# A change to a kernel

A Trainium2 kernel in Tile. Each change is traced through the code before it is run; then its result is given, and at the end why.

## The inputs

From the reference program:

~~~python
D_MODEL = 1024
BATCH = 1
SEQ = 128
DEPTH = 1
DEC_BATCH = 1
DEC_SEQ = 512
PAST_LEN = 256
GRID_W = 64
D_MIX = D_MODEL
D_RWKV = D_MIX // 2
HEAD_A = 64
N_HEADS_A = D_RWKV // HEAD_A
D_FNET = D_MIX // 4
N_FNET_GROUPS = 4
FNET_GW = D_FNET // N_FNET_GROUPS
D_POOL = D_MIX - D_RWKV - D_FNET
POOL_WINDOWS = (2, 4, 8, 16)
POOL_GW = D_POOL // len(POOL_WINDOWS)
DECAY_LORA = 64
AAA_LORA = 64
GATE_LORA = 128
N_DIR = 2
D_FF = 4 * D_MODEL
RMS_EPS = 1e-6
GN_EPS = 64e-5
R_OFF = 0
K_OFF = R_OFF + D_RWKV
V_OFF = K_OFF + D_RWKV
WD_OFF = V_OFF + D_RWKV
AD_OFF = WD_OFF + N_DIR * DECAY_LORA
GD_OFF = AD_OFF + N_DIR * AAA_LORA
SHIFT_END = GD_OFF + GATE_LORA
F_OFF = SHIFT_END
P_OFF = F_OFF + D_FNET
D_IN = P_OFF + D_POOL
kernel_name = "hybrid_rwkv7_fnet_pool_prefix_dit_step"
F32 = jnp.float32
_drawn_inputs = setup_inputs
def setup_inputs(seed: int = 0) -> dict:
    key = jax.random.key(seed)
    ks = jax.random.split(key, 32)
    nrm = lambda k, shape, s: jax.random.normal(k, shape, F32) * s
    D = D_MODEL
    return {
        "x_prompt": nrm(ks[0], (BATCH, SEQ, D), 1.0),
        "x_sample": nrm(ks[1], (DEC_BATCH, DEC_SEQ, D), 1.0),
        "state_wkv": nrm(ks[2], (DEC_BATCH, DEPTH, N_DIR, N_HEADS_A, HEAD_A, HEAD_A), 0.5),
        "c": nrm(ks[3], (DEC_BATCH, D), 1.0),
        "c_ctx": nrm(ks[4], (D,), 1.0),
        "w_ada": nrm(ks[5], (DEPTH, D, 6 * D), 0.5 * D ** -0.5),
        "b_ada": nrm(ks[6], (DEPTH, 6 * D), 0.02),
        "norm1_g": 1.0 + nrm(ks[7], (DEPTH, D), 0.05),
        "w_in": nrm(ks[8], (DEPTH, D, D_IN), D ** -0.5),
        "mu_shift": jax.random.uniform(ks[9], (DEPTH, SHIFT_END), F32),
        "w0": jax.random.uniform(ks[10], (DEPTH, N_DIR, D_RWKV), F32, -6.0, -1.0),
        "w_up": nrm(ks[11], (DEPTH, N_DIR, DECAY_LORA, D_RWKV), 0.1 * DECAY_LORA ** -0.5),
        "a0": nrm(ks[12], (DEPTH, N_DIR, D_RWKV), 0.1),
        "a_up": nrm(ks[13], (DEPTH, N_DIR, AAA_LORA, D_RWKV), 0.1 * AAA_LORA ** -0.5),
        "g_up": nrm(ks[14], (DEPTH, GATE_LORA, D_RWKV), GATE_LORA ** -0.5),
        "k_k": 0.85 + nrm(ks[15], (DEPTH, D_RWKV), 0.05),
        "k_a": 1.0 + nrm(ks[16], (DEPTH, D_RWKV), 0.05),
        "r_k": nrm(ks[17], (DEPTH, N_HEADS_A, HEAD_A), 0.1),
        "ln_x_w": 1.0 + nrm(ks[18], (DEPTH, D_RWKV), 0.05),
        "ln_x_b": nrm(ks[19], (DEPTH, D_RWKV), 0.02),
        "w_fnet": nrm(ks[20], (DEPTH, N_FNET_GROUPS, FNET_GW, FNET_GW), FNET_GW ** -0.5),
        "w_pool": nrm(ks[21], (DEPTH, len(POOL_WINDOWS), POOL_GW, POOL_GW), POOL_GW ** -0.5),
        "pool_scale": 1.0 + nrm(ks[22], (DEPTH, D_POOL), 0.05),
        "w_out": nrm(ks[23], (DEPTH, D_MIX, D), D_MIX ** -0.5),
        "norm2_g": 1.0 + nrm(ks[24], (DEPTH, D), 0.05),
        "w_ff1": nrm(ks[25], (DEPTH, D, D_FF), D ** -0.5),
        "w_ff2": nrm(ks[26], (DEPTH, D_FF, D), D_FF ** -0.5),
        "final_norm_g": 1.0 + nrm(ks[27], (D,), 0.05),
    }
def setup_inputs(seed=0):
    import zlib
    import numpy as np
    out = dict(_drawn_inputs(seed))
    spreads = {}
    factors = {'state_wkv': 6.341,
     'w_up': 6.604,
     'ln_x_w': 8.0,
     'ln_x_b': 48.388,
     'pool_scale': 8.0,
     'norm2_g': 4.065}
    for name, (base, spread) in spreads.items():
        noise = np.random.default_rng([zlib.crc32(name.encode()), seed]).standard_normal(out[name].shape)
        drawn = base * np.exp(spread * noise) if base else spread * noise
        out[name] = __import__('jax').numpy.asarray(drawn.astype(out[name].dtype))
    for name, factor in factors.items():
        out[name] = (out[name] * factor).astype(out[name].dtype)
    return out
~~~

## The kernel

This version passes the check below. Parts that the changes do not touch are left out, as marked.

~~~python
import itertools
import math
from contextlib import ExitStack
from types import SimpleNamespace
import numpy as np
import concourse.bass as bass
import concourse.bacc as bacc
import concourse.tile as tile
from concourse import mybir
from concourse.bass_utils import run_bass_kernel_spmd
F32 = mybir.dt.float32
F32R = mybir.dt.float32r
# ... lines 13 to 16 left out
P = 128
D = 1024
KB = 8
NP_ = 128
NS = 512
NT = NP_ + NS
# ... lines 23 to 41 left out
MI1 = (4,)
MI2 = (0, 3, 8)
MI3 = (0, 6, 8)
MI4 = (0, 0, 10)
MI5 = (0, 4, 8, 3)
MI6 = (0, 0, 0, 0, 3, 8)
MI7 = (0, 100)
MI8 = (102, 100, 100, 100, 100, 102, 0, 0)
MI9 = (104, 100, 0)
DN = 512
AH = 3
SLT = 1000000000
RD = 90.0
NB = 4
EWI = 0
EWO = 0
EPL = 1
EKD = 0
EPT = 0
ETA = 0
M1 = 0
# ... lines 63 to 71 left out
RB = 2
# ... lines 73 to 76 left out
GAP = 50.0
# ... lines 78 to 81 left out
GE = 200.0
SCHED = ("BL", "BP", "MR", "GAP", "DGAP", "EPS", "DN", "LA", "UG", "URG", "BE", "GE", "SLT", "NB", "BN", "PB")
STAGES = [{"BL": 500.0, "LA": 2, "BP": 6000.0, "GE": 100.0}, {"BE": 200.0, "MR": 0, "GE": 200.0}, {"BP": 4000.0, "NB": 4, "EPS": 50.0}, {"UG": 4}]
# ... lines 85 to 87 left out
WB = 3
NPAD = 1
FPO = 3
TA = 4
SR = 0.5
PR = 0.7
LA = 1
LT = 4
PW = 4
# ... lines 97 to 102 stand in the diff
ENGS = (mybir.EngineType.PE, mybir.EngineType.DVE, mybir.EngineType.Activation, mybir.EngineType.Pool)
LEVELS = (1, 2, 4, 8, 16, 32)
GROUPS = (((0, 1), (2, 3, 4, 5), (6, 7, 8, 9)), ((0, 1), (6, 7, 8, 9), (2, 3, 4, 5)))
PV = {}
_n = 0
for _name, _k in (("b_ada", 48), ("norm1_g", 8), ("mu_shift", 15), ("w0", 8), ("a0", 8), ("k_k", 4), ("k_a", 4),
                  ("r_k", 4), ("ln_x_w", 4), ("ln_x_b", 4), ("pool_scale", 2), ("norm2_g", 8)):
# ... lines 110 to 112 left out
def constants():
    f = np.float32
    c = {}
    c["ident"] = np.eye(P, dtype=f)
# ... lines 117 to 120 left out
    for i, m in enumerate(LEVELS):
        same = (s // (2 * m)) == (t // (2 * m))
# ... lines 123 to 152 left out
class Clock:
# ... lines 154 to 158 left out
    def __init__(self):
        self.free = dict.fromkeys("PVSGD", 0.0)
        self.done, self.used, self.slots = {}, {}, {}
        self.end = 0.0
# ... lines 163 to 177 left out
        if e == "V" and name in ("tensor_scalar", "scalar_tensor_tensor") and a[0].space != PSUM and len(a) < 4:
            return 68.0 + 0.52 * n
        if e == "G" and name != "tensor_tensor":
            return 160.0 + 0.83 * n
        return self.FIXED[e] + self.RATE[e] * n
    def tile(self, x):
        t = x.tensor
        n = t.name
        if n not in self.done:
            self.done[n] = self.used[n] = 0.0, "P"
            m = getattr(t, "tag_meta", None)
            if m is not None:
                q = self.slots.setdefault(t.cap_key, [])
                q.append(n)
                b = t.bufs or m.bufs
                if len(q) > b:
                    self.done[n] = self.used[q[-1 - b]]
        return n
    def note(self, e, name, out, a, k):
        rd = [self.tile(x) for x in list(a) + list(k.values()) if hasattr(x, "tensor")]
        outs = [self.tile(x) for x in (out, k.get("accum_out")) if x is not None]
        at = self.free["S" if e == "A" else e]
# ... lines 200 to 202 left out
        if e in "AD":
# ... lines 204 to 207 left out
            else:
                self.free["D"] = at + b / self.BW
# ... lines 210 to 215 left out
        if e not in "AD":
            self.end = max(self.end, t)
# ... lines 218 to 228 left out
class Task:
    def __init__(self, gen, clock, ready=0.0, **kw):
        self.gen, self.clock, self.ready, self.state = gen, clock, ready, None
        self.__dict__.update(kw)
    def step(self):
        c = self.clock
        c.end = self.ready
        self.state = next(self.gen, "end")
        self.ready = c.end + RD
        if isinstance(self.state, (int, float)):
            self.ready += self.state
        elif hasattr(self.state, "tensor"):
            self.ready = c.done[self.state.tensor.name][0] + RD
        return self.state != "end"
def build(nc, tc, T):
    es = ExitStack()
    DRAM = bass.MemoryType.DRAM
    clock = Clock()
    V = Timed(clock, "V", nc.vector)
    S = Timed(clock, "S", nc.scalar)
    G = Timed(clock, "G", nc.gpsimd)
    PE = Timed(clock, "P", nc.tensor)
    dma = Timed(clock, "D", nc.sync).dma_start
    mm = PE.matmul
    def pin(start):
        prev = {}
        for i in nc.cur_bb.bb.instructions[start:]:
            if i.engine in ENGS:
                if i.engine in prev:
                    tc.add_manual_dep(i, prev[i.engine], mybir.DependencyInfo(mybir.DependencyClass.NoSync, mybir.DependencyReason.DATA),
                                      reason="program order")
                prev[i.engine] = i.name
    cp = es.enter_context(tc.tile_pool(name="cp", bufs=1))
    wp = es.enter_context(tc.tile_pool(name="wp", bufs=WB))
    dp = es.enter_context(tc.tile_pool(name="dp", bufs=1, space=DRAM))
    psb = es.enter_context(tc.tile_pool(name="psb", bufs=8, space=PSUM))
    def pm():
        return psb.tile([P, 512], F32, tag="b", name="pb")
    ident = cp.tile([P, P], F32, name="ident")
    dma(ident[:], T["ident"])
    ccr = wp.tile([P, 4, P], F32, tag="raw", name="ccr", bufs=RB)[0:16, 0, :]
    dma(ccr, T["cc"])
    prr = wp.tile([P, 4, P], F32, tag="raw", name="prr", bufs=RB)[0:NPV, 0, :]
    dma(prr, T["params"])
    w_in = T["w_in"].rearrange("(kb p) n -> p kb n", p=P)
    w_out = T["w_out"].rearrange("(kb p) n -> p kb n", p=P)
    w_ff1 = T["w_ff1"].rearrange("(kb p) n -> p kb n", p=P)
    w_ff2 = T["w_ff2"].rearrange("(q kb p) n -> q p kb n", kb=KB, p=P)
    split_copy = [None]
    def order_after(i, before):
        tc.add_manual_dep(i, before.name, mybir.DependencyInfo(mybir.DependencyClass.NoSync, mybir.DependencyReason.DATA), reason="program order")
    def wsplit(src, c0, hf, lo_eng, raw=None, to=None):
        r = raw
        if r is None:
            r = wp.tile([P, 4, P], F32, tag="raw", name="raw", bufs=RB)
            dma(r[:], src[:, 4 * hf:4 * hf + 4, c0:c0 + P])
        hi, lo = to or [wp.tile([P, 4, P], F32R, tag=n, name=n) for n in ("whi", "wlo")]
        split_copy[0] = S.copy(hi[:], r[:]).ins
        lo_eng.tensor_tensor(lo[:], r[:], hi[:].bitcast(F32), op=ALU.subtract)
        return hi, lo
    def gemm_steps(pss, w, a, kb, first, last, extra=0):
        hi, lo = w
        ah, al = a
        k4 = kb % 4
        cols = (slice(0, HB), slice(HB, NT + extra))
        for h, cs in enumerate(cols):
            n = cs.stop - cs.start
            mm(pss[h][:, :n], hi[:, k4, :], ah[:, kb, cs], start=first, stop=False)
            yield
            mm(pss[h][:, :n], hi[:, k4, :], al[:, kb, cs], start=False, stop=False)
            yield
        for h, cs in enumerate(cols):
            mm(pss[h][:, :cs.stop - cs.start], lo[:, k4, :], ah[:, kb, cs], start=False, stop=last)
            if h == 0:
                yield
    def gemm_kb(*args):
        for _ in gemm_steps(*args):
            pass
    def gemm(src, c0, a, lo_eng, halves=(0, 1), extra=0):
        pss = [pm(), pm()]
        for n, hf in enumerate(halves):
            w = wsplit(src, c0, hf, lo_eng)
            for i in range(4):
                gemm_kb(pss, w, a, 4 * hf + i, n == 0 and i == 0, n == len(halves) - 1 and i == 3, extra)
        return pss
    prm = cp.tile([P, NPV], F32, name="prm")
    ps0 = pm()
    PE.transpose(ps0[:, 0:NPV], prr, ident[:NPV, :NPV])
    V.tensor_copy(prm[:], ps0[:, 0:NPV])
    ps0 = pm()
    PE.transpose(ps0[:, 0:16], ccr, ident[:16, :16])
# ... lines 320 to 324 left out
    sil = cp.tile([P, KB, 32], F32, name="sil")
# ... lines 326 to 334 left out
    def ada_steps(ks, slots, nk, ahead, queue=None):
        todo = [(k, h, k2) for k in ks for h in range(2) for k2 in range(KB // nk)]
        place = {}
        def load(n):
            if queue is None and n < len(todo):
                k, h, k2 = todo[n]
                pool, tag, bufs = slots[n % len(slots)]
                place[n] = pool.tile([P, nk, 512], F32, tag=tag, name="wa", bufs=bufs)
                c0 = k * D + 512 * h
                dma(place[n][:], T["w_ada"][nk * k2 * P:nk * (k2 + 1) * P, c0:c0 + 512].rearrange("(a p) n -> p a n", p=P))
        for n in range(ahead):
            load(n)
        for n, (k, h, k2) in enumerate(todo):
            load(n + ahead)
            r = place.pop(n) if queue is None else queue.pop(0)
            yield r[:]
            if k2 == 0:
                ps = pm()
            for i in range(nk):
                kb = nk * k2 + i
                q = 32 * (kb % 4)
                mm(ps[q:q + 32, :], sil[:, kb, :], r[:, i, :], start=(kb < 4), stop=(kb >= 4), tile_position=(0, q))
            if k2 < KB // nk - 1:
                continue
            asb = wp.tile([P, 512], F32, tag="raw", name="asb", bufs=RB)
            V.tensor_copy(asb[:], ps[:])
            yield
            ps2 = pm()
            for i in range(4):
                PE.transpose(ps2[:, i * P:(i + 1) * P], asb[:, i * P:(i + 1) * P], ident[:])
            ms = mod[:, 8 * k + 4 * h:8 * k + 4 * h + 4, :]
            V.tensor_reduce(ms, ps2[:].rearrange("p (n q c) -> p n c q", n=4, q=4)[:, :, 0:2, :], axis=mybir.AxisListType.X, op=ALU.add)
            V.tensor_tensor(ms, ms, pv("b_ada", 8 * k + 4 * h, 4).unsqueeze(2).broadcast_to([P, 4, 2]), op=ALU.add)
            yield
    def ada_load(pool, k, h, k2, tag):
        r = pool.tile([P, 2, 512], F32, tag=tag, name="wa")
        dma(r[:], T["w_ada"][2 * k2 * P:2 * (k2 + 1) * P, k * D + 512 * h:k * D + 512 * h + 512].rearrange("(a p) n -> p a n", p=P))
# ... lines 372 to 382 left out
    mcs = ExitStack()
    mc = mcs.enter_context(tc.tile_pool(name="mc", bufs=1))
# ... lines 385 to 398 left out
    acs = ExitStack()
    ap_ = acs.enter_context(tc.tile_pool(name="ap", bufs=1, side="right"))
    hh = ap_.tile([P, KB, NT + 2], F32R, name="hhi")
    hl = ap_.tile([P, KB, NT + 2], F32R, name="hlo")
    act1 = (hh, hl)
    pads = [ap_.tile([P, NT + 4], F32, name=f"pad{i}") for i in range(NPAD)]
    xin = [T["x_prompt"]] + [T["x_sample"][i * P:(i + 1) * P] for i in range(4)]
# ... lines 406 to 414 left out
    for q in range(2):
        G.tensor_copy(i2[HR[q]], ident[HR[q], HR[q]])
    V.tensor_copy(i16[:], i2[:])
    V.tensor_scalar(ik[:], i2[:], RS, None, op0=ALU.mult)
    for d in range(2):
        for x in XR[d]:
            for q in range(2):
                G.tensor_copy(x[HR[1 - q], q, :], ident[HR[1 - q], HR[1 - q]])
    fpd = [dp.tile([P, NT], F32, name=f"fpd{i}") for i in range(4)]
    ycd = [dp.tile([P, NT], F32, name=f"ycd{i}") for i in range(8)]
    ukd = [[dp.tile([P, NT], F32, name=f"ukd{j}{i}") for i in range(3)] for j in range(NJ)]
    npad = [0]
    def evac(pss, pp, o=0, b=None):
        for (to, ps, cs, i) in ((0, 0, slice(0, NP_), 0), (NP_, 0, slice(NP_, HB), 1), (HB, 1, slice(0, HB), 1)):
            to += 0 if o is None else (1 if to == 0 else 3)
            S.activation(pp[:, to:to + cs.stop - cs.start], pss[ps][:, cs], AF.Identity, bias=(bias(pss) if b is None else b)[:, i:i + 1])
    def bias(pss):
        if id(pss) not in biases:
            biases.clear()
            b = mp.tile([P, 2], F32, tag="bi", name="bi", bufs=2)
            S.copy(b[:], pss[1][:, HB:HB + 2])
# ... lines 436 to 446 left out
    def proj(pool, pss, mi, out, b=None):
        pp = padded(pool)
        evac(pss, pp, b=b)
        shift_a(mi, pp, out, V)
        shift_b(mi, pp, out, out)
    def padded(pool):
# ... lines 453 to 458 left out
        padset.append(padset.pop(0))
        return padset[-1]
    padset = []
    def cp(out, ps):
        n = math.prod(out.shape[1:])
        at = clock.done[ps.tensor.name][0] + 197.0
# ... lines 465 to 467 left out
        else:
            S.copy(out, ps)
# ... lines 470 to 477 left out
    def fnet(fp):
        dftc = fp.tile([P, P], F32, name="dftc")
        S.dma_start(dftc[:], T["dft_c"])
        dftp = fp.tile([P, 2 * P], F32, name="dftp")
        S.dma_start(dftp[:], T["dft_p"])
        wfn = fp.tile([P, 2, C], F32, name="wfn")
# ... lines 484 to 498 left out
        def load(t):
            dss.append(fp.tile([P, 2 * H1], F32, tag="ds", name="ds", bufs=2))
            S.dma_start(dss[-1][:], T["dft_s"][t * P:(t + 1) * P, :])
# ... lines 502 to 536 left out
    def pool_mix(fp):
# ... lines 538 to 549 left out
        for pb in range(2):
# ... lines 551 to 555 left out
            def doubling(shape, n, src, sl, tag):
                def new():
                    return fp.tile(shape, F32, tag=tag, name=tag, bufs=2)
# ... lines 559 to 564 left out
                lo, hi = 0, n + 2 * hw
                prev, w = cur, 1
                while w < wmax:
                    prev, cur = cur, new()
                    l, r = (1, 0) if w == 1 else (w // 2, w // 2)
                    lo, hi = lo + l, hi - r
# ... lines 571 to 597 left out
        ps = pm()
# ... lines 599 to 616 left out
    def first():
        with tc.tile_pool(name="pq", bufs=1) as pq:
# ... lines 619 to 621 left out
            xt, wa, ws = [], [], {}
            atags = [f"wa{i % 4}" for i in range(8)] + ["x1", "x2", "x3", "x4", "wa0", "wa1", "wa2", "wa3"]
            def wload(b, hf):
                ws[b, hf] = wp.tile([P, 4, P], F32, tag="raw", name="raw", bufs=RB) if b >= NRAW else pq.tile([P, 4, P], F32, name=f"w{b}{hf}") if b < 3 else w3[:, hf]
                dma(ws[b, hf][:], w_in[:, 4 * hf:4 * hf + 4, early[b][0]:early[b][0] + P])
            def load(n=4):
                for _ in range(n):
                    wa.append(ada_load(pq, *todo.pop(0), atags.pop(0)))
# ... lines 630 to 675 left out
            def turn(t):
# ... lines 677 to 697 left out
            def biasing():
# ... lines 699 to 708 left out
                asb = wp.tile([P, 512], F32, tag="raw", name="asb", bufs=RB)
# ... lines 710 to 737 left out
            order = [(0, 0), (1, 0), (2, 0), (0, 1), (1, 1), (2, 1), (3, 0), (3, 1), (4, 0), (4, 1)]
            def products(n, mid=iter(())):
# ... lines 740 to 742 left out
                for nb, nh in order[n + 1:n + 3]:
# ... lines 744 to 747 left out
                w = split.pop((b, hf))
                for i in range(4):
                    for _ in gemm_steps(banks[b], w, act1, 4 * hf + i, hf + i == 0, hf == 1 and i == 3, 2 if b >= NRAW else 0):
                        next(mid, None)
                for _ in mid:
                    pass
                if n == 9:
                    for _ in range(PRE):
                        step(gemms)
# ... lines 757 to 764 left out
                elif hf:
                    pps[b] = padded(pq)
                    for to, h, cs in ((1, 0, slice(0, NP_)), (NP_ + 3, 0, slice(NP_, HB)), (HB + 3, 1, slice(0, HB))):
                        S.copy(pps[b][:, to:to + cs.stop - cs.start], banks[b][h][:, cs])
# ... lines 769 to 771 left out
            for t in range(5):
# ... lines 773 to 776 left out
                turn(t)
# ... lines 778 to 798 left out
            dma(bones[:], T["bones"])
            dma(hsel[:], T["hsel"])
            dma(wup[:], T["w_up"])
            dma(aup[:], T["a_up"])
# ... lines 803 to 807 left out
            for _ in bsteps:
                pass
            dma(gup[:], T["g_up"])
            side.append(task(b))
    def begin(j, c=None):
        given = c is not None
        c = c if given else {}
        c.update(j=j, ydone=set(), kdone=set())
        for i, n in enumerate("krv" if not given else ""):
            c[n] = mp.tile([P, NT], F32, tag="u" + n, name=n, bufs=2)
            S.dma_start(c[n][:], ukd[j][i][:])
        for d in range(2):
            s = mp.tile([P, C], F32, tag="s0", name="s0", bufs=4)
            S.dma_start(s[:], T["state"][d, P * j:P * j + P, :])
# ... lines 822 to 829 left out
        rr = yield from rsq_bcast(sq, ALU.max, 1e-24, ALU.mult, 1.0)
        for cs, ps in rr:
# ... lines 832 to 837 left out
        c["at"] = clock.end + CAT
        ctx[j] = c
        for p0, np_ in ((0, 3), (3, 2)):
            ps = pm()
            for a in range(np_):
                PE.transpose(ps[:, a * P:(a + 1) * P], v[:, (p0 + a) * P:(p0 + a + 1) * P], ident[:])
            yield
            for i in range(2):
                S.copy(vt[HR[i], p0:p0 + np_].rearrange("p a h c -> p (a h c)"), ps[HR[1 - i], 0:np_ * P])
# ... lines 847 to 855 left out
                    V.memset(o[HR[1 - q], :, q, 3 * C:4 * C], 0.0)
                for b in bd:
                    G.memset(b[:], 0.0)
            fills.append(fill)
            r.append((o, bd))
        return r
# ... lines 862 to 868 stand in the diff
        return Task(gen, clock, clock.end if ready is None else ready, **kw)
    def step(q):
        t = q[0]
        if not t.step():
# ... lines 873 to 879 stand in the diff
        blocks.insert(GDP, (-1, 0, GD_OFF, 14))
        blocks[FPO:FPO] = [(None, i, (F_OFF, F_OFF + P, P_OFF, P_OFF + P)[i], None) for i in range(4)]
        loads = [(b[2], hf) for b in blocks for hf in range(2)]
        def load():
            if loads:
                c0, hf = loads.pop(0)
                return wsplit(w_in, c0, hf, G if EWI else V)
        w = load()
        for j, i, off, mi in blocks:
            pss = [pm(), pm()]
            for hf in range(2):
                for k4 in range(4):
                    if k4 == 1:
                        w2 = load()
                    for _ in gemm_steps(pss, w, act1, 4 * hf + k4, hf + k4 == 0, hf == 1 and k4 == 3, extra=2):
                        yield w[1]
                    if k4 != 3:
                        yield w[1]
                w = w2
                if hf == 0:
                    yield w[1]
            while aux:
                step(aux)
            u = sg if j == -1 else ap_.tile([P, NT], F32, tag="shq", name="shq", bufs=2)
            if j is None:
# ... lines 905 to 908 left out
            else:
# ... lines 910 to 912 left out
                def finish(j=j, i=i, mi=mi, pp=pp, u=u):
# ... lines 914 to 917 left out
                    if j == -1:
                        S.activation(sg[:], sg[:], AF.Tanh, scale=0.5)
                        V.tensor_scalar(sg[:], sg[:], 0.5, 0.5, op0=ALU.mult, op1=ALU.add)
                        late["sg"] = True
# ... lines 922 to 924 left out
                    if i == 2:
                        ready.add(j)
            aux.append(task(finish()))
            yield
    ready = {0}
# ... lines 930 to 939 left out
        def gtmp(tag, bufs=1):
# ... lines 941 to 945 left out
        ps = pm()
# ... lines 947 to 950 left out
        ps = pm()
# ... lines 952 to 974 left out
        S.activation(IP, L, AF.Exp, scale=-1.0)
# ... lines 976 to 1000 left out
    def group(c, d, g, pool, own, pc, AR, BK):
# ... lines 1002 to 1013 left out
        def v4(ps, wd, m=n):
# ... lines 1015 to 1029 left out
        ps = pm()
# ... lines 1031 to 1035 left out
        ps = pm()
# ... lines 1037 to 1049 left out
        ps = pm()
# ... lines 1051 to 1054 left out
        ps = pm()
# ... lines 1056 to 1090 left out
        ps = pm()
# ... lines 1092 to 1097 left out
        ps = pm()
# ... lines 1099 to 1103 left out
        ps = pm()
# ... lines 1105 to 1131 left out
        elif g == 1:
            ps = pm()
            for q in range(2):
                mm(ps[HR[q], 0:C], c[d]["s0"][HR[q], :], ident[HR[q], HR[q]], start=True, stop=True)
# ... lines 1136 to 1141 left out
        for ii, l in enumerate(range(n) if d == 0 else range(n - 1, -1, -1)):
# ... lines 1143 to 1154 left out
        if g == 0:
            x = c[d]["x"]
            ps = pm()
            for q in range(2):
                mm(ps[HR[q], 0:C], x[HR[q], q, :], ident[HR[q], HR[q]], start=True, stop=True)
            so = gtile([C], "so", bufs=1)
            S.copy(so[:], ps[:, 0:C])
            dma(T["out_state"][d, P * j:P * j + P, :], so[:])
        y = c["y"]
        if c0 not in c["ydone"]:
            c["ydone"].add(c0)
            S.copy(y[:, cs], psy[:, 0:w])
        else:
            V.tensor_tensor(y[:, cs], psy[:, 0:w], y[:, cs], op=ALU.add)
    def post(c):
        j, y = c["j"], c["y"]
        pss = mm2(bones[:], y)
        yield
        for cs, ps in pss:
# ... lines 1174 to 1180 left out
        pss = yield from rsq_bcast(sq, ALU.mult, 1.0 / C, ALU.add, 64e-5)
        for cs, ps in pss:
            V.scalar_tensor_tensor(y[:, cs], y[:, cs], pv("ln_x_w", j), ps, op0=ALU.mult, op1=ALU.mult)
        bo = tmp("sq")
        pss = mm2(bones[:], kds)
        yield
        for cs, ps in pss:
            V.tensor_tensor(bo[:, cs], ps, c["v"][:, cs], op=ALU.mult)
        V.scalar_tensor_tensor(y[:], y[:], pv("ln_x_b", j), bo, op0=ALU.add, op1=ALU.add)
        while "sg" not in late:
            yield
        pss = mm2(gup[:, P * j:P * j + P], sg)
        yield
        for cs, ps in pss:
            V.tensor_tensor(y[:, cs], ps, y[:, cs], op=ALU.mult)
        yield
        S.dma_start(ycd[j][:], y[:])
    def run_groups(todo):
        stages = [SimpleNamespace(**{**{k: globals()[k] for k in SCHED}, **x}) for x in STAGES]
# ... lines 1200 to 1207 left out
        turn = 0
        t0 = max(clock.free.values())
        clock.free = dict.fromkeys(clock.free, t0)
        def one_prep(j, g, d):
            tok = tokens.pop(0)
            out = []
            yield from prep(ctx[j], d, g, tok, out)
# ... lines 1215 to 1221 stand in the diff
            now = clock.free["P"]
            while todo and not preps and tokens and len(prepared) < q_.LA and todo[0][0] in ctx:
                j = todo[0][0]
                preps.append(task(one_prep(*todo.pop(0)), ctx[j]["at"]))
            for j in range(1, NJ):
                if j not in begun and j in ready and (j == 1 or j - 2 in done):
                    begun.add(j)
                    side.append(task(begin(j), now))
            while prepared and slots and len(active) < NW and "vt" in ctx[prepared[0][0]]:
                j, g, d, tok, ops, at = prepared.pop(0)
                sl = slots.pop(0)
# ... lines 1233 to 1239 stand in the diff
                now = clock.free["P"]
                busy = max(clock.free["V"], clock.free["S"])
                if preps and preps[0].ready <= now + q_.BE and busy <= now + (q_.BP if not prepared else q_.BL):
                    step(preps)
                    if not q_.PB:
                        break
                    continue
# ... lines 1247 to 1253 stand in the diff
                else:
                    break
            now = clock.free["P"]
            able = [a for n, a in enumerate(active) if not (a.state == "chain" and any(b.d == a.d for b in active[:n]))]
            for a in able:
                if a.state == "chain":
                    a.ready = max(a.ready, chained[a.d])
            ahead = sum(1 for x in todo if x[0] in ctx) + len(preps) + len(prepared)
            nxt = [x[0] for x in todo if x[0] not in ctx]
            was, late_g = late_g, bool(nxt) and nxt[0] not in ready and ahead <= q_.UG
            if late_g and not was:
                used = [0.0, 0.0]
            if gemms and (late_g and used[0] < q_.URG * used[1] or spent[0] < q_.MR * (now - t0)):
# ... lines 1267 to 1270 left out
                continue
            if not able:
                live = [q for q in queues if q]
                if live:
                    q = min(live, key=lambda q: max(q[0].ready, now))
                    step(q)
# ... lines 1277 to 1283 stand in the diff
                mm(pm()[:, 0:q_.DN], lm2[:, 0:P], lm2[:, 0:q_.DN], start=True, stop=True)
                if gap > 2 * q_.DGAP:
                    continue
            inner = a.state
            t = clock.free["P"]
            a.step()
            used[1] += clock.free["P"] - t
            if a.state == "chain":
                tokens.append(a.tok)
                slots.append(a.slot)
            if inner == "chain" or getattr(a, "inchain", False):
                a.inchain = True
                chained[a.d] = a.ready
            if a.state == "end":
                active.remove(a)
                left[a.j] -= 1
                if left[a.j] == 0:
                    def close(j=a.j):
                        yield from post(ctx[j])
                        done.add(j)
                    side.append(task(close()))
        while any(queues):
            for q in queues:
                if q:
                    step(q)
    done = set()
    gemms.append(task(in_rest()))
    tail[0] = gemms[0]
    first()
    def open_slots(pool, n, tag, ptok, ntok):
        slots.extend((pool, x) for x in make_sets(pool, n, tag))
        tokens.extend([ptok] * ntok)
    pA = mcs.enter_context(tc.tile_pool(name="pA", bufs=3))
    open_slots(pA, 3, "a", mcs.enter_context(tc.tile_pool(name="qA", bufs=TA)), TA)
    def side_pool(name, fn):
        with tc.tile_pool(name=name, bufs=1, side="right") as fp:
            yield from fn(fp)
    def gated(out, ps, h, k, b, in1):
        if h == 0:
            V.scalar_tensor_tensor(out[:, 0:NP_], ps[:, 0:NP_], mcol(k, b, 0), in1[:, 0:NP_], op0=ALU.mult, op1=ALU.add)
# ... lines 1324 to 1350 stand in the diff
                src = loads.pop(0)
                place.append(ra.tile([P, D], F32, tag="xq", name="xq", bufs=2))
# ... lines 1353 to 1359 stand in the diff
            yield
            (G if EPL else V).tensor_tensor(ml[:, kb, :], yc, mh[:, kb, :].bitcast(F32), op=ALU.subtract)
            yield
            load()
        for t in range(5):
            x = place.pop(0)
            yield x[:]
            for q in range(2):
                ps = pm()
                for i in range(4):
                    PE.transpose(ps[:, i * P:(i + 1) * P], x[:, (4 * q + i) * P:(4 * q + i + 1) * P], ident[:])
# ... lines 1371 to 1389 stand in the diff
    mcs.close()
    x1 = late["x1"]
    QW = 4 * HB
    es3 = ExitStack()
    fo = es3.enter_context(tc.tile_pool(name="fo", bufs=1))
    h2h = fo.tile([P, KB, NT + 2], F32R, name="h2h")
    h2l = fo.tile([P, KB, NT + 2], F32R, name="h2l")
    rs = fo.tile([P, NT], F32, name="rs")
    ones = fo.tile([P, 1], F32, name="ones")
    G.memset(ones[:], 1.0)
    sh2 = mod[:, 24:32, :]
    S.copy(h2h[:, :, NT:NT + 2], sh2)
    V.tensor_tensor(h2l[:, :, NT:NT + 2], sh2, h2h[:, :, NT:NT + 2].bitcast(F32), op=ALU.subtract)
# ... lines 1403 to 1416 stand in the diff
            for i, cs in SEG:
                S.activation(h2h[:, b, cs], xb[:, cs], AF.Copy, scale=gs2[:, b, i:i + 1])
                V.scalar_tensor_tensor(h2l[:, b, cs], xb[:, cs], gs2[:, b, i:i + 1], h2h[:, b, cs].bitcast(F32), op0=ALU.mult, op1=ALU.subtract)
            if b == 0:
                S.activation(ssq[:], xb, AF.Square)
            else:
# ... lines 1423 to 1425 left out
        ahead = [gemm(w_ff1, 0, (h2h, h2l), G, extra=2)]
        ps = pm()
# ... lines 1428 to 1430 left out
        V.tensor_scalar(st[:, 0:5], ps[:, 0:5], 1.0 / D, 1e-6, op0=ALU.mult, op1=ALU.add)
        G.tensor_tensor(st[:, 5:10], st[:, 0:5], half[:, 0:5], op=ALU.pow)
        ahead.append(gemm(w_ff1, P, (h2h, h2l), G, extra=2))
        A = mo.tile([P, 5, P], F32, name="rsb")
        V.tensor_copy(A[:], st[:, 5:10].unsqueeze(2).broadcast_to([P, 5, P]))
        for cs in PCS:
            ps = pm()
            for t in range(cs.start // P, cs.stop // P):
                PE.transpose(ps[:, t * P - cs.start:(t + 1) * P - cs.start], A[:, t, :], ident[:])
            S.copy(rs[:, cs], ps[:, 0:cs.stop - cs.start])
    ffp = es2.enter_context(tc.tile_pool(name="ffp", bufs=1, side="right"))
    fb = es2.enter_context(tc.tile_pool(name="fb", bufs=1, side="right"))
# ... lines 1443 to 1445 left out
    def operands(hp, kb):
        h2 = hp.tile([P, 2, NT], F32, tag="h2", name="h2")
        for k in range(2):
            b = kb + 4 * k
            V.tensor_tensor(h2[:, k, :], x1[:, b, :], rs[:], op=ALU.mult)
# ... lines 1451 to 1458 left out
        for n, ((hi, lo), v) in enumerate(vals):
            yield
            S.copy(hi[:, kb, :], v)
            for m, i, x, y in sums:
                if m == n + 1:
                    V.tensor_tensor(t[:, i, :], x, y, op=ALU.subtract)
                    yield
            if low:
                low.pop()()
            low.append(lambda lo=lo, hi=hi, v=v: V.tensor_tensor(lo[:, kb, :], v, hi[:, kb, :].bitcast(F32), op=ALU.subtract))
        yield
        low.pop()()
        yield
    def stream(todo):
        halves = [(src, c0, hf, a, extra) for src, c0, a, extra in todo for hf in range(2)]
        ws = []
        for n in range(3):
            ws.append(wsplit(*halves[n][:3], G))
            yield
        for n, (src, c0, hf, a, extra) in enumerate(halves):
            if hf == 0:
                pss = [pm(), pm()]
            for i in range(4):
                gemm_kb(pss, ws[n], a, 4 * hf + i, hf + i == 0, hf == 1 and i == 3, extra)
            yield pss if hf else None
            if 3 <= n + 2 < len(halves):
                ws.append(wsplit(*halves[n + 2][:3], G))
    def stage(fw, pairs):
        todo = [(p, x) for p in pairs for x in ("11", "12", "s2", "s3", "s1", "s4", "22")]
        raws, sums, ready_w = {}, {}, []
        def load(p):
            if p in pairs:
                raws[p] = []
                for k in range(2):
                    r = fw.tile([P, 4, 2, P], F32, tag="rw", name="rw", bufs=4)
                    dma(r[:], w_ff1[:, 4 * k:4 * k + 4, 2 * p * P:2 * (p + 1) * P].rearrange("p k (f c) -> p k f c", f=2))
                    raws[p].append(r)
# ... lines 1496 to 1500 left out
        def prepare_sum(n):
# ... lines 1502 to 1504 left out
            if x == "11":
                load(p + 1)
            a11, a12, a21, a22 = blocks(p)
            if x == "s2":
                wsum(p, "s1", a21, a22, ALU.add)
                wsum(p, "s2", sums[p, "s1"][:], a11, ALU.subtract)
            elif x == "s3":
                wsum(p, "s3", a11, a21, ALU.subtract)
            elif x == "s4":
                wsum(p, "s4", a12, sums[p, "s2"][:], ALU.subtract)
        def prepare_hi(n):
# ... lines 1516 to 1519 left out
            hi = fw.tile([P, 4, P], F32R, tag="fhi", name="fhi", bufs=6)
            lo = fw.tile([P, 4, P], F32R, tag="flo", name="flo", bufs=6)
            S.copy(hi[:], w)
            if x[0] != "s":
                G.tensor_tensor(lo[:], w, hi[:].bitcast(F32), op=ALU.subtract)
            ready_w.append((hi, lo, w))
        def prepare_lo(n):
            if n < len(todo) and todo[n][1][0] == "s":
                hi, lo, w = ready_w[n - done_w[0]]
                V.tensor_tensor(lo[:], w, hi[:].bitcast(F32), op=ALU.subtract)
# ... lines 1530 to 1534 left out
        def square(f, h, p, ps):
            b = (2 * p + f) % KB
# ... lines 1537 to 1616 left out
    def second(q):
# ... lines 1618 to 1628 left out
    for b, pss in enumerate(ahead):
# ... lines 1630 to 1632 left out
    for _ in range(3):
        next(seconds[0])
    while b < KB:
        pss = next(seconds[0])
# ... lines 1637 to 1642 left out
        for _ in range(OPQ):
            next(made, None)
    for q in range(4):
        if q:
            fh = ffp.tile([P, KB, NT], F32R, tag="fh", name="fh")
            fl = ffp.tile([P, KB, NT], F32R, tag="fl", name="fl")
            next(st, None)
# ... lines 1650 to 1653 left out
        for pss in seconds[q]:
            for f in left:
                for _ in f:
# ... lines 1657 to 1664 left out
            if q == 0:
                for _ in range(OPQ):
                    next(made, None)
            if q == 0 and b == FWB and pss:
                for _ in made:
                    pass
                es3.close()
                fw = es3.enter_context(tc.tile_pool(name="fw", bufs=1))
                st = stage(fw, list(range(4, 16)))
                next(st)
        add_out(*ended)
    pin(pinned)
    es3.close()
    with tc.tile_pool(name="op", bufs=2) as op:
        gf = op.tile([P, D], F32, name="gf", bufs=1)
        dma(gf[:], T["final_g"].broadcast_to([P, D]))
        outs = [T["y_prompt"]] + [T["y_sample"][i * P:(i + 1) * P] for i in range(4)]
        parts = {}
        def part(t, q):
            if q == 0:
                parts[t] = [op.tile([P, 4], F32, tag="st3", name="st3", bufs=5)]
            ps = pm()
            for i in range(4):
                PE.transpose(ps[:, i * P:(i + 1) * P], x1[:, 4 * q + i, t * P:(t + 1) * P], ident[:])
            junk = op.tile([P, 512], F32, tag="junk", name="junk", bufs=1)
            S.activation(junk[:], ps[:], AF.Square, accum_out=parts[t][0][:, q:q + 1])
            parts[t].append(ps)
        def stats(t):
            st = parts[t][0]
            V.tensor_tensor(st[:, 2:3], st[:, 0:1], st[:, 1:2], op=ALU.add)
            V.tensor_scalar(st[:, 2:3], st[:, 2:3], 1.0 / D, 1e-6, op0=ALU.mult, op1=ALU.add)
            G.tensor_tensor(st[:, 3:4], st[:, 2:3], half[:, 0:1], op=ALU.pow)
        def norm_out(t):
            st, *pss = parts.pop(t)
            o = op.tile([P, D], F32, tag="o", name="o", bufs=2)
            for q in range(2):
                qs = slice(q * 512, (q + 1) * 512)
                V.scalar_tensor_tensor(o[:, qs], pss[q][:], st[:, 3:4], gf[:, qs], op0=ALU.mult, op1=ALU.mult)
                if t > 2:
                    dma(outs[t][:, qs], o[:, qs])
            if t <= 2:
                dma(outs[t], o[:])
        old = [x[:].rearrange("p a b -> p (a b)")[:, 512 * i:512 * i + 512].rearrange("p (a b) -> p a b", a=4) for o in ops for x in o for i in range(2)]
        ws = {}
        for lo, hi in ((0, 384), (384, NT)):
            order = [(b, kb) for b in range(KB) for kb in range(KB)]
            if lo == 0:
                order[7:16] = [(1, kb) for kb in range(7)] + [(0, 7), (1, 7)]
            banks = {}
            for b, kb in order:
                if lo == 0 and kb % 4 == 0:
                    n = 2 * b + kb // 4
                    raw = None
                    if n >= WB:
                        raw = op.tile([P, 4, P], F32, tag="raw", name="raw", bufs=4)
                        dma(raw[:], w_ff2[3][:, kb:kb + 4, b * P:(b + 1) * P])
                    ws[b, kb // 4] = wsplit(w_ff2[3], b * P, kb // 4, V if WB <= n < WB + 5 else G, raw, to=None if n < WB else old[2 * (n - WB):2 * (n - WB) + 2])
                    if n >= WB:
                        order_after(split_copy[0], last[0])
                if kb == 0:
                    banks[b] = pm()[:, 0:hi - lo]
                ps = banks[b]
                wh, wl = ws[b, kb // 4]
                for w, x in ((wh, fh), (wl, fh), (wh, fl)):
                    mm(ps, w[:, kb % 4, :], x[:, kb, lo:hi], start=kb == 0 and w is wh and x is fh, stop=kb == 7 and x is fl)
                if kb < 7:
                    continue
                for i, (c0, c1) in enumerate(((0, NP_), (NP_, 384)) if lo == 0 else ((0, 0), (384, NT))):
                    if c1:
                        V.scalar_tensor_tensor(x1[:, b, c0:c1], ps[:, c0 - lo:c1 - lo], mcol(5, b, i), x1[:, b, c0:c1], op0=ALU.mult, op1=ALU.add)
                if lo and b in (1, 2, 3):
# ... lines 1736 to 1739 left out
                if lo and b in (5, 6):
# ... lines 1741 to 1746 left out
    es2.close()
    es.close()
def layout(inputs):
    a = {k: np.asarray(v) for k, v in inputs.items()}
    r = dict(constants())
    r["x_prompt"] = a["x_prompt"].reshape(NP_, D)
    r["x_sample"] = a["x_sample"].reshape(NS, D)
    r["state"] = a["state_wkv"].reshape(2, 512, C)
    r["cc"] = np.concatenate([a["c_ctx"].reshape(8, P), a["c"].reshape(8, P)], 0)
    r["params"] = np.concatenate([a[k].reshape(-1, P) for k in PV], 0)
    for k in ("w_ada", "w_in", "w_out", "w_ff1", "w_ff2"):
        r[k] = a[k][0]
    r["w_up"] = a["w_up"].reshape(P, 512)
    r["a_up"] = a["a_up"].reshape(P, 512)
    r["g_up"] = a["g_up"].reshape(P, 512)
    r["w_fnet"] = a["w_fnet"][0]
    r["w_pool"] = a["w_pool"][0]
    r["final_g"] = a["final_norm_g"].reshape(1, D)
    return {k: np.ascontiguousarray(v) for k, v in r.items()}
OUTS = {"y_prompt": (NP_, D), "y_sample": (NS, D), "out_state": (2, 512, C)}
def kernel(**inputs):
    arrays = layout(inputs)
    nc = bacc.Bacc("TRN2", target_bir_lowering=False, num_devices=1, dynamic_dma_scratch_size=4096)
    T = {}
    for k, v in arrays.items():
        T[k] = nc.dram_tensor(k, v.shape, mybir.dt.from_np(v.dtype), kind="ExternalInput").ap()
    for k, s in OUTS.items():
        T[k] = nc.dram_tensor(k, s, F32, kind="ExternalOutput").ap()
    with tile.TileContext(nc) as tc:
        build(nc, tc, T)
    r = run_bass_kernel_spmd(nc, [arrays], core_ids=[0]).results[0]
    return (r["y_prompt"].reshape(1, NP_, D), r["y_sample"].reshape(1, NS, D),
            r["out_state"].reshape(1, 1, 2, 8, C, C))
~~~

## The check

Each version is built for the chip and then run in the instruction-level simulator with its race detector on. The run must end, and the outputs must be finite and agree with the reference within bounds. A version can fail by a data race, a semaphore race, a deadlock, NaN or inf, wrong values, a read of memory that it has not written, or a refusal by the build. The simulator fills memory that was never written with NaN and refuses most reads of bytes that still belong to an earlier tile. Tile gives a tile its slot at its first write; tiles of one tag take their slots in the order in which the code first writes them, while other ready work may be reordered; a deadlock over slots is found when the kernel is built. The race detector takes semaphore waits and drains, with what follows from them, as order. Queue order serves between TensorE's matmuls and transposes, except in the row-tile case below; on another engine it does not order a compute instruction's write after an earlier compute instruction's read, whatever the distance. It also counts as data races, when nothing orders them, two engines on one PSUM bank and 32-partition quadrant, reads included; two matmuls from different row tiles of one tiling mode into one bank and quadrant; and two Pool instructions in which different Q7 cores both read or both write the same 16 partitions, the cores being counted from each operand's start partition. A wait on an engine's compute instruction covers its earlier compute instructions. Most reads of SBUF or PSUM bytes last written under another tensor's name are refused, padding included.

## Change 1, to the kernel above

~~~diff
--- before.py
+++ after.py
@@ -97,6 +97,7 @@
 DB = 0.0
 DC = 0.5
 RS = 1024.0
+NOUT = 2
 AHEAD = 4
 OPQ = 3
 FWB = 5
@@ -862,7 +863,7 @@
     nxr = [0, 0]
     fills = []
     ctx, slots, tokens = {}, [], []
-    aux, preps, side, slow, gemms = queues = [[] for _ in range(5)]
+    aux, preps, side, slow, slow2, gemms = queues = [[] for _ in range(6)]
     then = []
     late = {}
     def task(gen, ready=None, **kw):
@@ -873,7 +874,7 @@
             q.remove(t)
             if q and q is not gemms:
                 q[0].ready = max(q[0].ready, t.ready)
-    tail = [None]
+    tail = [None, SimpleNamespace(state="end")]
     lm2 = lmask[:].rearrange("p a b c -> p (a b c)")
     def in_rest():
         blocks = [(j, i, off + P * j, mi + j) for j in range(1, NJ) for i, (off, mi) in enumerate(KRV)]
@@ -1215,7 +1216,9 @@
             prepared.append((j, g, d, tok, out[0], clock.end))
         def gemm_step():
             t = clock.free["P"]
-            step(gemms)
+            n = next((n for n, x in enumerate(gemms) if x.ready <= t + 200.0), 0)
+            if not gemms[n].step():
+                gemms.pop(n)
             spent[0] += clock.free["P"] - t
         while todo or active or prepared or preps:
             q_ = stages[min(3, (total - len(todo)) // 6)]
@@ -1233,7 +1236,7 @@
                 if fills:
                     fills.pop(0)()
                 active.append(task(group(ctx[j], d, g, *sl, *ops), at, slot=sl, j=j, d=d, tok=tok))
-            if then and tail[0].state == "end" and not aux:
+            if then and all(t.state == "end" for t in tail) and not aux:
                 then.pop(0)()
             urgent = [q for q in (side, aux) if q and not any(x[0] in ctx for x in todo) and todo]
             for n in range(q_.NB):
@@ -1247,7 +1250,7 @@
                 if busy > now + (q_.BP if urgent else q_.BL if not n else q_.BN):
                     break
                 turn += 1
-                for q in ((aux, slow, side) if slow and turn % q_.SLT == 0 else (aux, side, slow)):
+                for q in (aux, side, slow, slow2) if turn % 2 else (aux, side, slow2, slow):
                     if q and q[0].ready <= now + q_.BE:
                         step(q)
                         break
@@ -1277,7 +1280,7 @@
                 continue
             a = min(able, key=lambda a: max(a.ready, now + q_.EPS))
             gap = a.ready - now
-            if gap > q_.GAP and gemms and gemms[0].ready <= now + q_.GE:
+            if gap > q_.GAP and gemms and min(x.ready for x in gemms) <= now + q_.GE:
                 gemm_step()
                 continue
             if gap > q_.DGAP:
@@ -1324,27 +1327,42 @@
             V.scalar_tensor_tensor(out[:, NP_:HB], ps[:, NP_:HB], mcol(k, b, 1), in1[:, NP_:HB], op0=ALU.mult, op1=ALU.add)
         else:
             V.scalar_tensor_tensor(out[:, HB:NT], ps[:, 0:HB], mcol(k, b, 1), in1[:, HB:NT], op0=ALU.mult, op1=ALU.add)
-    def out_half():
-        w = wsplit(w_out, 0, 1, G if EWO else V)
-        for b in range(KB):
-            pss = [pm(), pm()]
-            for k4 in range(4):
-                if k4 == 1 and b + 1 < KB:
-                    w2 = wsplit(w_out, (b + 1) * P, 1, G if EWO else V)
-                for _ in gemm_steps(pss, w, (late["mh"], late["ml"]), k4, k4 == 0, k4 == 3):
+    def out_first():
+        parts = [(b, k) for b in range(KB) for k in range(2)]
+        def load(n):
+            if n < len(parts):
+                b, k = parts[n]
+                if k == 0:
+                    return wsplit(w_out, b * P, 1, G if EWO else V)
+                r = wp.tile([P, 4, P], F32, tag="raw", name="raw", bufs=RB)
+                dma(r[:, 0:NOUT], w_out[:, 0:NOUT, b * P:(b + 1) * P])
+                hi, lo = [wp.tile([P, 4, P], F32R, tag=n, name=n) for n in ("whi", "wlo")]
+                S.copy(hi[:, 0:NOUT], r[:, 0:NOUT])
+                (G if EWO else V).tensor_tensor(lo[:, 0:NOUT], r[:, 0:NOUT], hi[:, 0:NOUT].bitcast(F32), op=ALU.subtract)
+                return hi, lo
+        w = load(0)
+        for n, (b, k) in enumerate(parts):
+            if k == 0:
+                pss = [pm(), pm()]
+            mh, ml = late["m"][k]
+            for k4 in range(NOUT if k else 4):
+                if k4 == 1:
+                    w2 = load(n + 1)
+                for _ in gemm_steps(pss, w, (mh, ml), k4, k == 0 and k4 == 0, k == 1 and k4 == NOUT - 1):
                     yield w[1]
                 yield w[1]
             w = w2
-            for h in range(2):
-                gated(late["x1"][:, b, :], pss[h], h, 2, b, late["x1"][:, b, :])
+            if k:
+                for h in range(2):
+                    gated(late["x1"][:, b, :], pss[h], h, 2, b, late["x1"][:, b, :])
     es2 = ExitStack()
     def prepare_out():
         rx = es2.enter_context(tc.tile_pool(name="rx", bufs=1, side="right"))
         ra = mcs.enter_context(tc.tile_pool(name="ra", bufs=1, side="right"))
         x1 = late["x1"] = rx.tile([P, KB, NT], F32, name="x1")
-        mh = late["mh"] = ra.tile([P, 4, NT], F32R, name="mh")
-        ml = late["ml"] = ra.tile([P, 4, NT], F32R, name="ml")
-        loads = [ycd[4 + kb][:] for kb in range(4)] + [x for x in xin]
+        late["m"] = [[ra.tile([P, n, NT], F32R, name=f"m{n}{x}") for x in "hl"] for n in (4, NOUT)]
+        order = [(0, kb, 4 + kb) for kb in range(4)] + [(1, kb, kb) for kb in range(NOUT)]
+        loads = [ycd[c][:] for _, _, c in order] + [x for x in xin]
         place = []
         def load():
             if loads:
@@ -1353,7 +1371,8 @@
                 S.dma_start(place[-1][:, 0:src.shape[1]], src)
         load()
         load()
-        for kb in range(4):
+        for m, kb, _ in order:
+            mh, ml = late["m"][m]
             yc = place.pop(0)[:, 0:NT]
             yield yc
             S.copy(mh[:, kb, :], yc)
@@ -1371,19 +1390,24 @@
                 yield
                 S.copy(x1[:, 4 * q:4 * q + 4, t * P:(t + 1) * P], ps[:].rearrange("p (a b) -> p a b", a=4))
             load()
-        gemms.append(task(out_half()))
+        gemms.insert(0, task(out_first()))
     def second():
         acs.close()
         gemms.append(task(ada_steps((2, 4, 3, 5), [(wp, "whi", WB), (wp, "wlo", WB)], 1, AH)))
-        def more():
-            yield from side_pool("fp", fnet)
-            yield from side_pool("fp2", pool_mix)
-            yield from prepare_out()
-        slow.append(task(more()))
+        fp = fps.enter_context(tc.tile_pool(name="fp", bufs=1, side="right"))
+        fp2 = fps.enter_context(tc.tile_pool(name="fp2", bufs=1, side="right"))
+        tail[0] = task(fnet(fp))
+        tail[1] = task(pool_mix(fp2))
+        slow.append(tail[0])
+        slow2.append(tail[1])
+    fps = ExitStack()
+    def third():
+        fps.close()
+        slow.append(task(prepare_out()))
     if PIN:
         pin(0)
     start = len(nc.cur_bb.bb.instructions)
-    then.append(second)
+    then.extend([second, third])
     run_groups([(j, g, d) for j in range(NJ) for g in range(3) for d in range(2)])
     pin(start)
     gscale(gs2, 4, "norm2_g")
@@ -1403,14 +1427,22 @@
     with tc.tile_pool(name="mo", bufs=1) as mo:
         mh = mo.tile([P, 4, NT], F32R, name="mh2")
         ml = mo.tile([P, 4, NT], F32R, name="ml2")
-        for kb in range(4):
+        NR = 4 - NOUT
+        for kb in range(NR):
             yc = mo.tile([P, NT], F32, tag="yc", name="yc2", bufs=4)
-            dma(yc[:], ycd[kb][:])
+            dma(yc[:], ycd[NOUT + kb][:])
             S.copy(mh[:, kb, :], yc[:])
             V.tensor_tensor(ml[:, kb, :], yc[:], mh[:, kb, :].bitcast(F32), op=ALU.subtract)
         ssq = mo.tile([P, NT], F32, name="ssq")
         for b in range(KB):
-            pss = gemm(w_out, b * P, (mh, ml), G, (0,))
+            r = wp.tile([P, 4, P], F32, tag="raw", name="raw", bufs=RB)
+            dma(r[:, 0:NR], w_out[:, NOUT:4, b * P:(b + 1) * P])
+            whi, wlo = [wp.tile([P, 4, P], F32R, tag=n, name=n) for n in ("whi", "wlo")]
+            S.copy(whi[:, 0:NR], r[:, 0:NR])
+            G.tensor_tensor(wlo[:, 0:NR], r[:, 0:NR], whi[:, 0:NR].bitcast(F32), op=ALU.subtract)
+            pss = [pm(), pm()]
+            for kb in range(NR):
+                gemm_kb(pss, (whi, wlo), (mh, ml), kb, kb == 0, kb == NR - 1)
             xb = x1[:, b, :]
             for h in range(2):
                 gated(xb, pss[h], h, 2, b, xb)
~~~

### Trace

1. Hunks in order.
 - `NOUT = 2` is a new constant.
 - `queues` grows to six with `slow2`, and `tail` gets a second entry.
 - `gemm_step` now steps the first ready task in `gemms`, not always the head.
 - The `then` gate asks that every tail has ended. The slow loop alternates `slow` and `slow2`, and the gap test takes the minimum over `gemms`.
 - `out_half` becomes `out_first`: 16 parts, tags `raw`, `whi`, `wlo`, two PSUM banks per block.
 - `prepare_out` makes `m4h/l` and `m2h/l`, loads `ycd[4..7]` then `ycd[0..1]`, and inserts `out_first` at index 0 of `gemms`.
 - `second` opens `fp` and `fp2` together; `third` closes them and starts `prepare_out`.
 - The `mo` section handles only `NR = 2` blocks, `ycd[2..3]`.

2. Is the contraction still complete? Part k=0 uses `wsplit(w_out, b * P, 1, ...)`, rows kb 4..7, with `m[0]` filled from `ycd[4..7]`. Part k=1 uses `w_out[:, 0:NOUT, ...]` with `m[1]` from `ycd[0..1]`. The tail uses `w_out[:, NOUT:4, ...]` with `ycd[NOUT + kb]`, 2 and 3. That is eight blocks, once each. Accumulation starts at k=0, k4=0 and stops at k=1, k4=1: one group per bank half, never restarted. The tail starts at kb 0 and stops at kb 1. The values agree.

3. Are unwritten slices of the short weights read? The k=1 load writes `hi[:, 0:NOUT]`, and its loop reads k4 0 and 1 only. In the tail `k4 = kb % 4` is 0 or 1, against `0:NR`. `w2 = load(n + 1)` runs at k4 == 1, which both lengths reach; at n = 15 it returns None and nothing follows. The comprehension variable `n` in `load` has its own scope. Copies on ScalarE and subtractions on VectorE or Pool touch SBUF only, so the operands are legal.

4. Are `ycd[0]` and `ycd[1]` written before `prepare_out` loads them? They come from `S.dma_start(ycd[j][:], y[:])` in `post`. No line of `third` tests `done`. However, `in_rest` must end before `second`, and `begin(j)` asks `j - 2 in done`. Those lines do not force `post(1)` first, since the projections of j=3 may end before group j=1 does. The pacing by gaps makes `in_rest` late, and fnet plus pool_mix follow it, so the order is likely but not closed by a printed line.

5. Does `third` fire at all? `then.pop(0)()` sits inside the main loop; the drain `while any(queues)` does not call it. If fnet and pool_mix finish only in the drain, `late["x1"]` is missing. The timing rests on the cost clock, partly left out. Possible, not shown.

6. Space: `fp` and `fp2` are now live together, after `acs.close()` freed two operands of 8·642·4 = 20,544 bytes each. `ra` grows by two tiles of 5,120 minus nothing, about 10 KiB. The total cannot be formed from the printed lines. The right-side stack closes in order: `fp2`, `fp`, then `rx`, `ra`.

7. Now `gemms`. Before the change it was strictly first in, first out: `ada_steps` ran to its end before `out_half` allocated anything. Now `gemms.insert(0, task(out_first()))` puts the new task in front of a possibly unfinished `ada_steps`, and `gemm_step` mixes both. What do they share? `ada_steps` was given `[(wp, "whi", WB), (wp, "wlo", WB)]`, with `AH = 3`, so its tiles live in the same three slots per tag as `out_first`'s weights.

8. Live tiles of ada. At first `load(0..2)` takes whi, wlo, whi; at n = 0 `load(3)` takes wlo, then it yields. Live: a0, a2 in whi and a1, a3 in wlo. At n = 1 a0 has been read and a4 takes whi: live a1..a4, again two and two. A middle trip, n = 30: live a30..a33, two and two. Only from n = 61 of 64 does the count fall.

9. Live tiles of `out_first`. `load(0)` takes one whi and one wlo (call them A0): whi is then full, 2 + 1 = 3. At k4 == 1 of part 0, `load(1)` makes A1: a fourth live whi for `WB = 3`. Its first write, `S.copy(hi[:, 0:NOUT], ...)`, must await the release of A0 or of an ada tile. No reader finishing either has been emitted: A0 still has k4 = 1..3, and ada's next matmul needs another step of ada.

10. Does that wait resolve? `pin(start)` holds program order on PE, DVE, Activation and Pool, so all later ScalarE work stands behind this copy. A release needs a later PE instruction. The A0 matmuls themselves do not need A1. Yet A0 has about eighteen more yields, and `gemm_step` is called one yield at a time, in gaps between steps of `group`, `prep` and `aux`. Those groups issue PE matmuls whose operands come from ScalarE copies emitted after A1's copy. PE then waits at such a matmul for ScalarE, ScalarE waits for a slot, and the slot waits for an A0 matmul behind PE's stalled one. That is a cycle. Ada is no rescue, because `out_first`, at index 0 and ready since `yield w[1]` names an old tile, is picked first.

11. Could the free-slot order save it? Any one of three slots would do, but every one is held by a tile with unemitted readers, so the choice does not matter. The clock in `Clock.tile` models `used[q[-1 - b]]` only from reads already noted, so the scheduler does not see the stall either.

12. Does ada overlap `out_first`? Ada has 4·2·8 = 64 loads of 256 KiB and steps only in gaps; fnet and pool_mix now run side by side, which brings `prepare_out` forward. The pick among several `gemms` and the insert at 0 matter only if ada is still unfinished. Printed lines contain no test that ada has ended before the insert. The exact moment depends on left-out costs.

13. PSUM: with overlap ada holds one `ps` over eight steps and `out_first` two banks. That adds pressure on the eight shared banks in the same direction.

14. `gated` reads `mcol(2, b)`; ada does k = 2 first, in its first 16 trips, so this is probably written by then.

15. Weighing: arithmetic, slices and operands close. Open are the timing of `third`, of `post(1)`, and the oversubscribed `whi`/`wlo` slots. The last is the strongest: four live tiles on three slots under pinned order, while ada still holds two tiles of a tag. The forecast is a slot deadlock found at the build; a pass remains possible if ada ends before the insert.

Verdict before the run: it deadlocks (chance of passing: 40 in 100).

### Result

The version deadlocked.

~~~text
DeadlockException: Deadlock detected!
Tile raw_8152 (needed by I-8153, InstDMACopy from kernel.py::228) is waiting for a slot of tag 'raw' (without tag= or offset=, a tile's tag is its name) of pool 'wp' (bufs=2); all of that tag's slots are held by raw_7802, raw_8079.
Tile whi_7804 (needed by I-7806, InstTensorCopy from kernel.py::228) is waiting for a slot of tag 'whi' (without tag= or offset=, a tile's tag is its name) of pool 'wp' (bufs=3); all of that tag's slots are held by wa_7500, wa_7522, whi_7715.
If the tiles on a line above must be live at the same time, raise bufs= for their tag or give some of them another tag.
  line 1807, in kernel: with tile.TileContext(nc) as tc:
~~~

## Trying a fix

Step 9 found it: `whi_7804` is the second weight of `out_first`, and `wa_7500`, `wa_7522` and `whi_7715` fill `bufs=3`; `raw_8152` queues behind. The repair must end `ada_steps` before `out_first` enters `gemms`, which needs no more SBUF or PSUM than separate tags would.

~~~diff
--- before.py
+++ after.py
@@ -1391,4 +1391,6 @@
                 S.copy(x1[:, 4 * q:4 * q + 4, t * P:(t + 1) * P], ps[:].rearrange("p (a b) -> p a b", a=4))
             load()
+        while gemms:
+            yield
         gemms.insert(0, task(out_first()))
     def second():
~~~

With `gemms` empty, every `ada_steps` read has been emitted before `load(0)`, so `out_first` has at most two live tiles per weight tag, against three slots. The waiting task emits nothing and its `ready` rises by `RD`, so other queues, and the final drain, still advance. Code before the wait is unchanged. Risks left are a later slot or space fault, and the early read of `ycd[1]`; passing is likelier than not. Chance of passing: 81 in 100.

The patched version passed the check.

The pass confirms that no slot deadlock is left; it does not show where `ada_steps` ended, and the patched version was not run on a chip. The cure orders more than needed: `gemms` now holds one task at a time, so the pick in `gemm_step` and the insert at 0 lose their use. The repair therefore need not end `ada_steps` first: separate slots for ada in `second` would keep the overlap, if SBUF has room for them. "the second weight" is unproven: the message prints no part.

## Why change 1 failed

The rule, from the message: when every slot of its tag is held, a tile's first write waits until a holder is released. Under pinned engine order, the last reader of at least one holder must not stand behind work that awaits this write. Before the change, `gemm_step` stepped only the head of `gemms`, so ada's last read was emitted before `out_half` wrote its first weight.

On a chip. The build stops while the instructions are being ordered, so no program exists and nothing reaches a chip.

The trace in hindsight. The forecast was right. Steps 7 to 9 decided it; on recount 64 loads, four live ada tiles and 18 remaining yields hold.

Step 6, "then `rx`, `ra`" as closing order, is false: `mcs.close()` closes `ra` first, and `es2.close()` closes `rx` later.

Step 10's stall through group matmuls rests partly on left-out bodies, as does step 11's claim about the clock.

Step 12's "steps only in gaps" is too narrow: the `if not able:` branch and the closing drain step `gemms` too. Its doubt is settled: ada still held slots when `out_first` had begun.

Steps 4 and 5 named the missing `done` test and the `then` call absent from the drain. The patched version keeps those lines and passed, so neither fault was met there.

To carry over. When a change lets two generators that ran one after the other interleave, add up their simultaneously live tiles per shared tag against `bufs`, and check whether pinned engine order puts a slot's releasing reader behind the write that waits for it.
